# A change to a kernel

A Trainium2 kernel in raw Bass. Each change is traced through the code before it is run; then its result is given, and at the end why.

## The inputs

From the reference program:

~~~python
D_MODEL = 1024
BATCH = 1
SEQ = 256
DEPTH = 1
GRID_W = 64
CTX_LEN = 256
RMS_EPS = 1e-6
N_MOD = 6
NA_HEADS = 8
NA_HEAD_DIM = 64
NA_WIDTH = NA_HEADS * NA_HEAD_DIM
WIN_ROWS = 8
WIN_COLS = 16
NA_QCB = 16
NA_KCB = 32
HG_HEADS = 4
HG_DK = 128
HG_DV = 128
HG_KEY_WIDTH = HG_HEADS * HG_DK
HG_WIDTH = HG_HEADS * HG_DV
HG_CHUNK = 64
GQA_Q_HEADS = 8
GQA_KV_HEADS = 2
GQA_HEAD_DIM = 64
GQA_Q_WIDTH = GQA_Q_HEADS * GQA_HEAD_DIM
GQA_KV_WIDTH = GQA_KV_HEADS * GQA_HEAD_DIM
GQA_BLOCK = 128
ROPE_THETA = 10000.0
N_BRANCHES = 3
BRANCH_W = 512
N_GROUPS = 4
EXPERTS_PER_GROUP = 4
N_EXPERTS = N_GROUPS * EXPERTS_PER_GROUP
TOP_K = 2
EXPERT_HIDDEN = 512
IN_SPLITS = (NA_WIDTH, NA_WIDTH, NA_WIDTH,
             HG_KEY_WIDTH, HG_KEY_WIDTH, HG_KEY_WIDTH, HG_WIDTH, HG_WIDTH,
             GQA_Q_WIDTH, GQA_KV_WIDTH, GQA_KV_WIDTH,
             D_MODEL, D_MODEL, D_MODEL)
kernel_name = 'hybrid_na_hgrn2_gqa_hmoe_dit'
_drawn_inputs = setup_inputs
def setup_inputs(seed: int = 0) -> dict:
    key = jax.random.key(seed)
    ks = iter(jax.random.split(key, 32))
    d = D_MODEL
    def nrm(shape, s):
        return jax.random.normal(next(ks), shape, jnp.float32) * s
    return {
        'x': nrm((BATCH, SEQ, d), 1.0),
        'c': nrm((BATCH, d), 1.0),
        'ctx': nrm((BATCH, CTX_LEN, d), 1.0),
        'c_ctx': nrm((d,), 1.0),
        'w_ada': nrm((DEPTH, d, N_MOD * d), 0.5 * d ** -0.5),
        'b_ada': nrm((DEPTH, N_MOD * d), 0.02),
        'g_mix': 1.0 + nrm((DEPTH, d), 0.1),
        'g_ffn': 1.0 + nrm((DEPTH, d), 0.1),
        'w_in': nrm((DEPTH, d, IN_COLS), d ** -0.5),
        'na_rpb': nrm((DEPTH, NA_HEADS, 2 * WIN_ROWS - 1, 2 * WIN_COLS - 1), 0.1),
        'hg_lb_logits': nrm((DEPTH, 2, HG_KEY_WIDTH), 1.0),
        'hg_norm_g': 1.0 + nrm((DEPTH, HG_DV), 0.1),
        'gqa_qnorm_g': 1.0 + nrm((DEPTH, GQA_HEAD_DIM), 0.1),
        'gqa_knorm_g': 1.0 + nrm((DEPTH, GQA_HEAD_DIM), 0.1),
        'w_branch': nrm((DEPTH, N_BRANCHES, BRANCH_W, d), BRANCH_W ** -0.5),
        'w_out': nrm((DEPTH, d, d), d ** -0.5),
        'w_group_router': nrm((DEPTH, d, N_GROUPS), d ** -0.5),
        'b_group_router': nrm((DEPTH, N_GROUPS), 0.01),
        'w_expert_router': nrm((DEPTH, d, N_EXPERTS), d ** -0.5),
        'b_expert_router': nrm((DEPTH, N_EXPERTS), 0.01),
        'w_exp_gate': nrm((DEPTH, N_EXPERTS, d, EXPERT_HIDDEN), d ** -0.5),
        'w_exp_up': nrm((DEPTH, N_EXPERTS, d, EXPERT_HIDDEN), d ** -0.5),
        'w_exp_down': nrm((DEPTH, N_EXPERTS, EXPERT_HIDDEN, d), EXPERT_HIDDEN ** -0.5),
        'g_final': 1.0 + nrm((d,), 0.1),
    }
def setup_inputs(seed=0):
    import zlib
    import numpy as np
    out = dict(_drawn_inputs(seed))
    spreads = {}
    factors = {'b_ada': 3.642,
     'g_mix': 2.972,
     'na_rpb': 8.0,
     'hg_norm_g': 4.031,
     'gqa_qnorm_g': 8.0,
     'gqa_knorm_g': 8.0,
     'b_group_router': 53.874,
     'b_expert_router': 64.0,
     'g_ffn': 4.481}
    for name, (base, spread) in spreads.items():
        noise = np.random.default_rng([zlib.crc32(name.encode()), seed]).standard_normal(out[name].shape)
        drawn = base * np.exp(spread * noise) if base else spread * noise
        out[name] = jnp.asarray(drawn.astype(out[name].dtype))
    for name, factor in factors.items():
        out[name] = (out[name] * factor).astype(out[name].dtype)
    return out
~~~

## The kernel

This version passes the check below. Parts that the changes do not touch are left out, as marked.

~~~python
import numpy as np
import concourse.bass as bass
from concourse import mybir
from concourse.alu_op_type import AluOpType as ALU
from contextlib import ExitStack
F32 = mybir.dt.float32
I32 = mybir.dt.int32
I8 = mybir.dt.int8
ACT = mybir.ActivationFunctionType
AX = mybir.AxisListType
P = 128
D = 1024
KD = D // P
L = 256
NT = L // P
GRID = 64
ROWS = L // GRID
WR, WC = 8, 16
HD = 64
NH = 8
HGH = 4
NE = 16
NG = 4
EPG = NE // NG
# ... lines 25 to 27 left out
CAP = 64
PAIRS = NE // 2
# ... lines 30 to 32 left out
NEG = -1e30
RB = ROWS + 2
ROUTES = NG + NE
# ... lines 36 to 40 left out
SLOT = 4096
# ... lines 42 to 44 left out
LAST = PAIRS - 1
STORED = LAST * P
# ... lines 47 to 50 left out
MIX_K = KD // MIXES
# ... lines 52 to 68 left out
ROW_GROUPS = (4, 5, 10, 11)
# ... lines 70 to 100 left out
def build(nc, d):
    ctx = ExitStack()
    with ctx:
        TOTAL = 56451
        sb = ctx.enter_context(nc.sbuf_tensor("sb", [P, TOTAL], F32))
        banks = [ctx.enter_context(nc.psum_tensor(f"bank{i}", [P, 512], F32)) for i in range(8)]
# ... lines 107 to 109 left out
        pv_bank = banks[7]
        route_bank = (banks[7], banks[6])
        def at(start, *dims):
            n = int(np.prod(dims))
            v = sb[:, start:start + n]
            if len(dims) == 2:
                v = v.rearrange("p (a b) -> p a b", b=dims[1])
            if len(dims) == 3:
                v = v.rearrange("p (a b c) -> p a b c", b=dims[1], c=dims[2])
            return v
# ... lines 120 to 126 left out
        X = at(A0 + 9216, 8, L)
# ... lines 128 to 145 left out
        C0 = F0 + 8192
        rstd_row = at(C0, 512)
        QR = at(C0 + 1024, 4, L)
        row5 = at(C0 + 1024, D)
        v_hg = at(C0 + 2048, 4, 512)
        x_nat = at(C0 + 2048, NT, D)
        ada_rows = at(C0 + 2048, 2, 512)
        AT = at(C0 + 4096, 4, 512)
# ... lines 154 to 163 left out
        y_sb = at(C0 + 7168, D)
# ... lines 165 to 174 left out
        S_now = [at(C0 + 12288 + 256 * i, NT, P) for i in range(2)]
        y_back = at(5 * SLOT, 2 * NT, D)
        acc, sq_out = at(6 * SLOT, NT, D), (at(6 * SLOT + 2048, 1024), at(6 * SLOT + 3072, 1024))
        normed, xg, g_last = at(7 * SLOT, NT, D), at(7 * SLOT + 2048, NT, 512), at(7 * SLOT + 3072, D)
# ... lines 179 to 181 left out
        def keep(n, *dims):
            v = at(pos[0], *dims) if dims else at(pos[0], n)
            pos[0] += n
            assert pos[0] <= TOTAL, pos[0]
            return v
        small = keep(SMALL)
        def sm(name):
            o, dims = SM[name]
            return small[:, o:o + int(np.prod(dims))] if len(dims) == 1 else at(E0 + o, *dims)
        ident, ones, slots_iota = sm("ident"), sm("ones"), sm("iota")
# ... lines 192 to 209 left out
        r_all = keep(2 * ROUTES, NT, ROUTES)
        r_gm, r_gs, r_sm = keep(2), keep(2), keep(2)
        r_m1, r_m2, r_w1, r_w2, r_d = keep(2), keep(2), keep(2), keep(2), keep(2)
        r_const = keep(ROUTES)
        x1_part, x1_bias = keep(4), keep(2)
# ... lines 215 to 230 stand in the diff
        ada_sum.update({6: at(C0 + 11264, 512), 7: at(C0 + 11776, 512), 8: at(C0 + 12288, 512),
                        9: quarter[:, 0:512]})
        places = [slot[s][:, 2048 * h:2048 * h + 2048] for s in RING_SLOTS for h in range(2)]
        places = [[p[:, 512 * b:512 * b + 512] for b in range(4)]
                  for p in places + [spare.rearrange("p t d -> p (t d)"), tables_half]]
# ... lines 236 to 242 stand in the diff
            return ctx.enter_context(nc.semaphore(name))
        x_in = [sem(f"x_in{i}") for i in range(4)]
# ... lines 245 to 247 left out
        sq_by = {"act": sem("sq_by_act"), "dve": sem("sq_by_dve")}
        c_in, small_in, bias_in, masks_in, xnat_in, glast_in = [sem(n) for n in (
# ... lines 250 to 256 stand in the diff
        out_by = {"act": sem("fill_out_act"), "dve": sem("fill_out_dve")}
        shared_ready, shared_out = sem("shared_ready"), sem("shared_out")
# ... lines 259 to 273 left out
        x1_ready, x1_sum, x1_root, xn_ready = sem("x1_ready"), sem("x1_sum"), sem("x1_root"), sem("xn_ready")
        x1_bias_ready, x1_rec = sem("x1_bias_ready"), sem("x1_rec")
        xT_ready = sem("xT_ready")
        xT_out = {"act": sem("xT_out_act"), "dve": sem("xT_out_dve")}
        shift_ready, shift_sum, const_ready = sem("shift_ready"), sem("shift_sum"), sem("const_ready")
# ... lines 279 to 287 stand in the diff
        y_stored, y_in = sem("y_stored"), [sem(f"y_in{i}") for i in range(2 * NT)]
        gather_ready, h_out = sem("gather_ready"), sem("h_out")
        gate_ready, up_ready, silu_ready = sem("gate_ready"), sem("up_ready"), sem("silu_ready")
        he_ready, turned, heT_ready = sem("he_ready"), sem("hidden_turned"), sem("heT_ready")
        down_ready, y_out = sem("down_ready"), sem("y_out")
# ... lines 293 to 295 left out
        xg_ready, stored = sem("xg_ready"), sem("stored")
        fin_by = {"act": sem("fin_ready_act"), "dve": sem("fin_ready_dve")}
        v_step, p_step, a_step = sem("vector_step"), sem("pool_step"), sem("scalar_step")
# ... lines 299 to 323 left out
        def _(sp):
# ... lines 325 to 347 left out
            for g in range(MIXES):
                sp.dma_start(ada_mix[g].rearrange("p a b -> p (a b)"), d["ada_mix"][g, :, :]).then_inc(mix_in[g], 16)
                cols = slice(1024 * g, 1024 * g + 1024)
# ... lines 351 to 354 left out
            for n, name in enumerate(FRONT):
# ... lines 356 to 365 left out
                cols = SLOT // 2 if name == "gkv" else SLOT
# ... lines 367 to 380 left out
                if name == "gate2":
                    sp.wait_ge(b_ready, 1)
                    sp.dma_start(b_rows, d["b_rows"][:, 0:2, :]).then_inc(brow_in, 16)
                    sp.dma_start(row5.rearrange("p (a b) -> p a b", a=2), d["b_rows"][:, 2:4, :]).then_inc(row5_in, 16)
                    sp.dma_start(x_nat, d["x_nat"]).then_inc(xnat_in, 16)
# ... lines 386 to 419 left out
            sp.wait_ge(up_ready, LAST)
# ... lines 421 to 423 left out
            with sp.If(n_pass > 1):
                with sp.Fori(1, n_pass) as p:
                    with sp.Fori(0, PAIRS) as j:
                        sp.wait_ge(down_ready, (p * PAIRS + j) * 2)
# ... lines 428 to 439 stand in the diff
            steps = [0]
            def link(ins):
                steps[0] += 1
                ins.then_inc(p_step, 1)
                pool.wait_ge(p_step, steps[0])
# ... lines 445 to 448 left out
                pool.tensor_tensor(c_, sm("cos"), gn, ALU.mult)
                last = pool.tensor_tensor(s_, sm("sin"), gs, ALU.mult)
# ... lines 451 to 494 left out
            for n in range(LAST):
                pool.wait_ge(token_rows_ready, 2 * n + 2)
                pool.wait_ge(y_out, 2 * n + 2)
                pool.indirect_dma_start(d["y_rows"][:, :], bass.IndirectOffsetOnAxis(token_rows[:, n:n + 1], 0), y_sb, None,
# ... lines 499 to 509 stand in the diff
        def _(act):
            act.dma_start(cvec, d["cvec"]).then_inc(c_in, 16)
# ... lines 512 to 521 left out
            act.activation(rstd_row, pv_bank[:, :], ACT.Sqrt, bias=sm("eps"), scale=1.0 / D).then_inc(rms_root, 1)
            for g in range(MIXES):
# ... lines 524 to 526 left out
                act.activation(ada_rows[:, g % 2, :], score[g % 2][:, :], ACT.Copy).then_inc(mix_out, 1)
            act.wait_ge(lb_in, 1)
            act.activation(lb_e, lb_e, ACT.Exp).then_inc(lb_ready, 1)
            def fill(n):
                name, i, who = FILLS[n]
                assert who == "act"
                ps = banks[BANK_OF[n]]
                act.wait_ge(fill_ready, n + 1)
                two = ps[:, :].rearrange("p (a b) -> p a b", a=2)
                done = out_by["act"]
                if name in ("ff", "fb"):
                    act.activation(forget[:, :, 4 * (name == "fb") + i, :], two, ACT.Sigmoid).then_inc(done, 1)
                elif name in ("hq", "hg"):
                    raw, sig = (QR, sig_q) if name == "hq" else (bT, sig_g)
                    act.activation(raw[:, 2 * i:2 * i + 2, :], two, ACT.Copy)
                    act.activation(sig[:, 2 * i:2 * i + 2, :], two, ACT.Sigmoid).then_inc(done, 1)
                elif name == "hi":
                    act.activation(v_hg[:, i, :], ps[:, :], ACT.Copy).then_inc(done, 1)
                elif name == "nk":
                    act.activation(na_k[:, i, :], ps[:, :], ACT.Copy).then_inc(done, 1)
                elif name == "nq":
                    act.activation(na_q[:, 2 * i:2 * i + 2, :], two, ACT.Copy, scale=QSCALE).then_inc(done, 1)
                elif name == "nv":
                    if i == 0:
                        act.wait_ge(silu_hg, 2)
                    act.activation(na_v[:, i, :], ps[:, :], ACT.Copy).then_inc(done, 1)
                elif name == "gq":
                    act.activation(gq[:, i, :], ps[:, :], ACT.Copy).then_inc(done, 1)
                elif name == "gkv":
                    act.activation(gkv[:, 2 * i:2 * i + 2, :], two, ACT.Copy).then_inc(done, 1)
                elif name[:4] == "gate":
                    c = 4 * int(name[4:]) + 2 * i
                    if c == 0:
                        act.wait_ge(shared_out, shared_no("s0", 1) + 1)
                    act.activation(gates[:, c:c + 2, :], two, ACT.Copy).then_inc(done, 1)
            def level_keys(v):
                m = 1 << (v - 1)
                act.wait_ge(xy_ready, v + 1)
                dst = k_level.rearrange("p h l -> p (h l)").rearrange("p (b s m) -> p b s m", s=2, m=m)
# ... lines 566 to 583 left out
            for i in range(STEPS):
# ... lines 585 to 592 left out
                if i == G_STEP:
                    act.wait_ge(g_sum, 1)
                    act.activation(g_ms, g_ms, ACT.Sqrt, bias=sm("eps"), scale=1.0 / HD).then_inc(g_root, 1)
# ... lines 596 to 600 left out
            for t in range(NT):
                for i in range(2):
                    u = 2 * t + i
                    cols = slice(512 * i, 512 * i + 512)
# ... lines 605 to 612 left out
                    if i == 0:
                        act.activation(x1_bias[:, t:t + 1], x1_part[:, u:u + 1], ACT.Identity, bias=sm("eps"),
                                       scale=1.0 / D).then_inc(x1_bias_ready, 1)
                act.wait_ge(x1_bias_ready, t + 1)
                act.activation(stat[:, t:t + 1], x1_part[:, u:u + 1], ACT.Sqrt, bias=x1_bias[:, t:t + 1],
                               scale=1.0 / D).then_inc(x1_root, 1)
            act.wait_ge(x1_rec, NT)
            act.wait_ge(xT_ready, 2 * NT)
            act.activation(x_nat[:, 1, :], x_nat[:, 1, :], ACT.Copy, scale=x1_inv[:, 1:2]).then_inc(xn_ready, 1)
            act.wait_ge(gexp_in, 1)
            act.activation(r_eg, r_eg, ACT.Exp).then_inc(gexp_out, 1)
            act.wait_ge(gexp_in, 2)
            act.activation(r_d, r_d, ACT.Exp).then_inc(gexp_out, 1)
            def pair(n):
                act.wait_ge(gate_ready, n + 1)
                act.wait_ge(he_ready, n)
                act.activation(sl, banks[2][:, :], ACT.Silu).then_inc(silu_ready, 1)
                act.wait_ge(turned, n + 1)
                act.wait_ge(down_ready, 2 * n)
# ... lines 632 to 641 stand in the diff
                u = 2 * i + t
                return act.activation(sq_out[i][:, 512 * t:512 * t + 512], acc[:, t, 512 * i:512 * i + 512], ACT.Square,
# ... lines 644 to 656 left out
            for t in range(NT):
# ... lines 658 to 661 left out
                act.activation(stat[:, 2 + t:3 + t], fin_part[:, NT + t:NT + t + 1], ACT.Sqrt, bias=fin_bias[:, t:t + 1],
                               scale=1.0 / D).then_inc(fin_root, 1)
            for t in range(NT):
                act.wait_ge(xg_ready, t + 1)
# ... lines 666 to 682 stand in the diff
                if i == 0:
                    take_slot(g)
                if name in ("fb", "nk"):
                    for k in range(KD):
                        ins = pe.matmul(ps[:, :], lhs(w, k, i * P), hT[:, k, :], start=(k == 0), stop=(k == KD - 1))
                elif name in ("hq", "hg", "nq") or name[:4] == "gate":
                    for c in range(2):
                        for k in range(KD):
                            ins = pe.matmul(ps[:, c * L:(c + 1) * L], lhs(w, k, (2 * i + c) * P), hT[:, k, 0:L],
                                            start=(k == 0), stop=(k == KD - 1))
                elif name in ("hi", "nv", "gq"):
                    for k in range(KD):
                        ins = pe.matmul(ps[:, :], hT[:, k, i * P:(i + 1) * P], w[:, k * 512:(k + 1) * 512],
                                        start=(k == 0), stop=(k == KD - 1))
                elif name == "gkv":
                    for c in range(2):
                        for k in range(KD):
                            t = 2 * i + c
                            ins = pe.matmul(ps[:, c * 256:(c + 1) * 256], hT[:, k, t * P:(t + 1) * P],
                                            w[:, k * 256:(k + 1) * 256], start=(k == 0), stop=(k == KD - 1))
                elif name[:2] == "br":
                    b = int(name[2])
                    src = (aT, bT, cT)[b]
                    for c in range(2):
                        for k in range(4):
# ... lines 708 to 718 stand in the diff
                    pe.sem_inc(w_used, 1)
            def take_shared(n):
# ... lines 721 to 767 left out
            def outputs():
                pe.wait_ge(xy_ready, LEVELS + 2)
                pe.wait_ge(shared_out, shared_no("lev8", 1) + 1)
                for i in range(2):
                    ps = take_shared(shared_no("o", i))
                    for hh in range(2):
                        h = 2 * i + hh
                        for t in range(NT):
                            o = ps[:, hh * L + t * P:hh * L + (t + 1) * P]
                            cols = slice(h * P, (h + 1) * P)
# ... lines 778 to 936 left out
            def keep_warm(n):
                for _ in range(n):
                    pe.matmul(banks[2][:, 0:256], ident, small[:, 0:256], start=True, stop=True)
# ... lines 940 to 949 left out
            def route(t, h):
                if t == 0 and h == 0:
                    pe.wait_ge(const_ready, 1)
                if t == 0:
                    pe.wait_ge(xT_out["dve"], h + 1)
                elif h == 0:
                    pe.wait_ge(xT_out["act"], 1)
                else:
                    pe.wait_ge(xT_out["dve"], 3)
                for c in range(4):
                    k = 4 * h + c
                    ins = pe.matmul(route_bank[t][:, 0:ROUTES], xT[t][h][:, c, :], sm("router")[:, k, 0:ROUTES],
                                    start=(k == 0), stop=(k == KD - 1))
# ... lines 963 to 990 stand in the diff
                    pe.wait_ge(h_out, 2 * n)
                for i in halves:
                    for c in range(4):
                        for t in range(NT):
                            ins = pe.matmul(banks[i][:, c * P:(c + 1) * P], x_nat[:, t, (4 * i + c) * P:(4 * i + c + 1) * P],
                                            S[:, t, :], start=(t == 0), stop=(t == NT - 1))
# ... lines 997 to 1006 stand in the diff
                return lambda k, e: places[(2 * (q + k // 4) + e) % LAP][k % 4]
            def whole(m, o=0):
                return lambda k, e: slot[PASS_SLOTS[m][e]][:, o + k * 512:o + (k + 1) * 512]
            def take_half(q):
# ... lines 1011 to 1018 stand in the diff
                        take_half(q + k // 4)
                    if n is not None and k % 4 == 0:
                        pe.wait_ge(h_out, 2 * n + (k // 4 + 1))
                    for e in range(2):
                        ins = pe.matmul(bank[e * CAP:(e + 1) * CAP, :], lhsT[:, k, e * CAP:(e + 1) * CAP], weights_at(k, e),
# ... lines 1024 to 1029 left out
            def gate(n, weights_at, q=None):
                pe.wait_ge(silu_ready, n)
                two_experts(banks[2], weights_at, KD, h_sb, q=q, n=n).then_inc(gate_ready, 1)
            def up(n, weights_at, q=None):
                pe.wait_ge(he_ready, n)
                two_experts(banks[3], weights_at, KD, h_sb, q=q).then_inc(up_ready, 1)
# ... lines 1036 to 1041 left out
            def down(n, i, weights_at, q=None):
                if i == 0:
                    pe.wait_ge(heT_ready, n + 1)
                    pe.wait_ge(y_out, 2 * n)
                two_experts(banks[4 + i], weights_at, KH, heT, q=q).then_inc(down_ready, 1)
            def turn_weighted(n):
                pe.wait_ge(weighted, n - (LAST - 1))
                pe.wait_ge(cutT_ready, n - LAST)
# ... lines 1050 to 1052 left out
            def scatter(n, halves=range(2)):
                pe.wait_ge(cutT_ready, n - (LAST - 1))
                for i in halves:
                    pe.wait_ge(y_out, 2 * n + (i + 1))
# ... lines 1057 to 1063 stand in the diff
                if n < LAST:
                    tokens_of_slots(n, S_now[n % 2])
                if n < LAST:
                    gather(n + 1, S_now[(n + 1) % 2], (0,))
# ... lines 1068 to 1077 left out
            with pe.If(n_pass > 1):
                with pe.Fori(1, n_pass) as p:
                    with pe.Fori(0, PAIRS) as j:
                        n = p * PAIRS + j
                        pe.wait_ge(scat_out, (n - LAST) * 4)
# ... lines 1083 to 1095 left out
        def _(dve):
            steps = [0]
            def link(ins):
                steps[0] += 1
                ins.then_inc(v_step, 1)
                dve.wait_ge(v_step, steps[0])
# ... lines 1102 to 1111 left out
            def add_ada(g):
                n = shared_no("ada", g)
                ps = shared_wait(n)
                if g in ROW_GROUPS:
# ... lines 1116 to 1118 left out
                    dst = row2[:, 512 * r:512 * r + 512]
                    dve.tensor_tensor(dst, ps[:, :], b_rows[:, r, :], ALU.add).then_inc(shared_out, 1)
                else:
                    parts, dst = ps[:, :].rearrange("p (c q) -> p c q", c=4), mod[:, 4 * g:4 * g + 4, 0]
# ... lines 1123 to 1125 left out
            for g in range(MIXES):
                ks = slice(MIX_K * g, MIX_K * g + MIX_K)
# ... lines 1128 to 1253 left out
                dve.scalar_tensor_tensor(out=bT, in0=o_sb, scalar=sm("hg_g"), in1=bT, op0=ALU.mult, op1=ALU.mult)\
# ... lines 1255 to 1285 left out
            def values_out(k):
                dve.wait_ge(pv_ready, 4 * (k + 1))
                dst = (aT if k < 2 else cT)[:, :, (k % 2) * P:(k % 2 + 1) * P]
# ... lines 1289 to 1314 left out
            link(dve.tensor_tensor(A_ffn, A_ffn, sm("g_ffn"), ALU.mult))
# ... lines 1316 to 1337 left out
            dve.tensor_tensor(r_const, r_const, sm("router_b"), ALU.add).then_inc(const_ready, 1)
            dve.wait_ge(xnat_in, 16)
            def residual(n):
                i, t = int(FILLS[n][0][3]), FILLS[n][1]
                cols = slice(512 * i, 512 * i + 512)
                dve.wait_ge(fill_ready, n + 1)
                dve.tensor_tensor(spare[:, t, cols], banks[BANK_OF[n]][:, :], row2[:, cols], ALU.mult).then_inc(dve_out, 1)
                dve.wait_ge(dve_out, emptied(n)[1])
                dve.tensor_tensor(x_nat[:, t, cols], x_nat[:, t, cols], spare[:, t, cols], ALU.add).then_inc(x1_ready, 1)
# ... lines 1347 to 1349 left out
            def rstd(t):
                dve.wait_ge(x1_root, t + 1)
                dve.reciprocal(x1_inv[:, t:t + 1], stat[:, t:t + 1]).then_inc(x1_rec, 1)
                dve.wait_ge(x1_rec, t + 1)
            def logits(t):
                dve.wait_ge(router_ready, t + 1)
                return dve.scalar_tensor_tensor(out=r_all[:, t, :], in0=route_bank[t][:, 0:ROUTES],
                                                scalar=x1_inv[:, t:t + 1], in1=r_const, op0=ALU.mult, op1=ALU.add)
            first_out = fill_no("out0")
# ... lines 1359 to 1412 stand in the diff
                link(dve.tensor_scalar(r_w1, r_d, 1.0, None, ALU.add))
                link(dve.tensor_tensor(r_w1, r_w1, r_gs, ALU.mult))
                link(dve.reciprocal(r_w1, r_w1))
                link(dve.tensor_tensor(r_w2, r_w1, r_d, ALU.mult))
            def weighted_choices():
                dve.tensor_tensor(oh1, oh1, wide(r_w1, NE), ALU.mult)
# ... lines 1419 to 1432 stand in the diff
                iota = slots_iota.unsqueeze(1).unsqueeze(1).broadcast_to([P, NT, 2, CAP])
                dve.tensor_tensor(dst.rearrange("p t (e c) -> p t e c", c=CAP), iota, experts_of(posm, j),
                                  ALU.is_equal).then_inc(cut_ready, 1)
            def weigh(src, n, j):
                dve.wait_ge(cut_ready, n + 1)
# ... lines 1438 to 1444 stand in the diff
                    dve.wait_ge(gather_ready, 2 * n + (i + 1))
                    for c in range(4):
                        k = 4 * i + c
                        ins = dve.tensor_scalar(h_sb[:, k, :], banks[i][:, c * P:(c + 1) * P], A_ffn[:, k:k + 1],
                                                mod[:, 3 * KD + k, 0:1], ALU.mult, ALU.add)
                    ins.then_inc(h_out, 1)
            def gated(n):
# ... lines 1452 to 1454 left out
                dve.tensor_tensor(he, sl, banks[3][:, :], ALU.mult).then_inc(he_ready, 1)
            def turned_out(n):
                dve.wait_ge(turn_ready, n - (LAST - 1))
                dve.tensor_copy(ST_now, banks[7][:, 0:NT * P].rearrange("p (t c) -> p t c", t=NT)).then_inc(cutT_ready, 1)
# ... lines 1459 to 1461 left out
            def scattered(n, halves=range(2)):
                for i in halves:
                    for t in range(NT):
                        dve.wait_ge(scat_ready, 4 * (n - LAST) + (2 * i + t + 1))
                        y = acc[:, t, 512 * i:512 * i + 512]
                        ins = dve.tensor_tensor(y, y, banks[(0, 1, 7, 2)[2 * i + t]][:, :], ALU.add)
                        ins.then_inc(scat_out, 1)
            def rows_of_tokens(n):
# ... lines 1470 to 1495 stand in the diff
            dve.wait_ge(row5_in, 16)
            for i in range(2):
                dve.wait_ge(row5_ready, i + 1)
                part = row5[:, 512 * i:512 * i + 512]
                dve.tensor_tensor(part, part, banks[4 + i][:, :], ALU.add).then_inc(row5_out, 1)
# ... lines 1501 to 1513 left out
            for t in range(NT):
                dve.tensor_scalar(acc[:, t, :], x_nat[:, t, :], stat[:, t:t + 1], None, ALU.mult)
            dve.drain()
            dve.sem_inc(acc_ready, 1)
            gated(LAST)
# ... lines 1519 to 1526 stand in the diff
            dve.drain()
            scaled_tokens()
# ... lines 1529 to 1548 left out
            for t in range(NT):
# ... lines 1550 to 1552 left out
                dve.scalar_tensor_tensor(out=normed[:, t, 512:1024], in0=acc[:, t, 512:1024], scalar=stat[:, 2 + t:3 + t],
                                         in1=g_last[:, 512:1024], op0=ALU.mult, op1=ALU.mult).then_inc(fin_by["dve"], 1)
SM = {}
# ... lines 1556 to 1562 stand in the diff
    SMALL += int(np.prod(_dims))
SMALL_FIRST = SM["ones"][0]
def columns(v):
    return v.reshape(-1, P).T
def shape_constants():
    f = np.float32
    i = np.arange(P)
    rank = np.arange(NE, 0, -1, dtype=f)
# ... lines 1571 to 1575 left out
    cos = np.concatenate([np.cos(ang)] * 2, axis=-1).reshape(NT, P, HD).transpose(1, 0, 2)
    sin = np.concatenate([-np.sin(ang), np.sin(ang)], axis=-1).reshape(NT, P, HD).transpose(1, 0, 2)
    return {
        "ident": np.eye(P, dtype=f), "ones": np.ones((P, P), f),
        "upto": (i[:, None] <= i[None, :]).astype(f),
# ... lines 1581 to 1587 stand in the diff
    out = np.zeros((P, LEVELS - 1, P), np.int8)
    for v in range(LEVELS - 1):
# ... lines 1590 to 1594 left out
def bias_layout(rpb):
    col = np.arange(GRID)
# ... lines 1597 to 1612 left out
def kernel(**inputs):
# ... lines 1614 to 1619 left out
    part = {}
# ... lines 1621 to 1623 left out
        part[name] = w_in[:, at_:at_ + n]
# ... lines 1625 to 1684 left out
~~~

## The check

Each version is built for the chip and then run in the instruction-level simulator with its race detector on. The run must end, and the outputs must be finite and agree with the reference within bounds. A version can fail by a data race, a semaphore race, a deadlock, NaN or inf, wrong values, a read of memory that it has not written, or a refusal by the build. The simulator fills memory that was never written with NaN and refuses most reads of bytes that still belong to an earlier tile. The race detector takes semaphore waits and drains, with what follows from them, as order. Queue order serves between TensorE's matmuls and transposes, except in the row-tile case below; on another engine it does not order a compute instruction's write after an earlier compute instruction's read, whatever the distance. It also counts as data races, when nothing orders them, two engines on one PSUM bank and 32-partition quadrant, reads included; two matmuls from different row tiles of one tiling mode into one bank and quadrant; and two Pool instructions in which different Q7 cores both read or both write the same 16 partitions, the cores being counted from each operand's start partition. A wait on an engine's compute instruction covers its earlier compute instructions. Most reads of SBUF or PSUM bytes last written under another tensor's name are refused, padding included.

## Change 1, to the kernel above

~~~diff
--- before.py
+++ after.py
@@ -215,16 +215,15 @@
         r_t, r_sel, r_eg = keep(8, NT, NG), keep(8, NT, NG), keep(8, NT, NG)
         r_em, r_et = keep(32, NT, NE), keep(32, NT, NE)
         oh1, oh2 = keep(32, NT, NE), keep(32, NT, NE)
-        member, comb, posm = keep(32, NT, NE), keep(32, NT, NE), keep(32, NT, NE)
+        member, posm = keep(32, NT, NE), keep(32, NT, NE)
         count, over = keep(1), keep(3)
         passes_f = keep(1)
-        slot_of, slot_ok = keep(32, NT, NE), keep(4)
-        slot_at, slot_w = keep(4), keep(4)
+        slot_weight = keep(LAST)
         SW_now, ST_now = at(C0 + 6144, NT, P), at(C0 + 6144 + NT * P, NT, P)
         x1_inv = keep(2)
         spare = keep(NT * D, NT, D)
         xT = [[at(C0 + 6144, 4, P), at(C0 + 6656, 4, P)],
-              [at(C0 + 12288, 4, P), at(C0 + 5120, 4, P)]]
+              [at(C0 + 5632, 4, P), at(C0 + 5120, 4, P)]]
         ada_part = [spare[:, i, :] for i in range(2)]
         ada_sum = {g: at(F0 + 4096 + 512 * i, 512) for i, g in enumerate(ROW_GROUPS)}
         ada_sum.update({10: at(C0, 512), 11: at(C0 + 512, 512)})
@@ -236,7 +235,8 @@
         places.append([q[:, 512 * b:512 * b + 512] for q in (at(C0 + 4096, SLOT // 4), quarter) for b in range(2)])
         fin_part, fin_bias = keep(4), keep(2)
         token_rows = ctx.enter_context(nc.sbuf_tensor("token_rows", [P, LAST], I32))
-        token_of = keep(NT * NE, NT, NE)
+        token_weight = keep(2 * NT * NE, NT, 2 * NE)
+        token_of, comb = [token_weight.rearrange("p t (e k) -> p t e k", k=2)[:, :, :, k] for k in range(2)]
         masks = ctx.enter_context(nc.sbuf_tensor("masks", [P, LEVELS - 1, P], I8))
         passes = ctx.enter_context(nc.sbuf_tensor("passes", [1, 1], I32))
         def sem(name):
@@ -250,7 +250,7 @@
             "c_in", "small_in", "bias_in", "masks_in", "xnat_in", "glast_in")]
         w_in_ = [sem(f"weights_in{i}") for i in range(FSLOTS)]
         place_in = [sem(f"place_in{i}") for i in range(LAP)]
-        pass_in = [[sem(f"pass_in{m}{e}") for e in range(2)] for m in range(3)]
+        pass_in = [sem(f"pass_in{m}") for m in range(3)]
         w_used = sem("weights_used")
         ada_in, ada_part_used, ada_summed = [sem("ada_in0"), sem("ada_in1")], sem("ada_part_used"), sem("ada_summed")
         fill_ready = sem("fill_ready")
@@ -279,9 +279,10 @@
         router_ready, gexp_in, gexp_out = sem("router_ready"), sem("gexp_in"), sem("gexp_out")
         member_ready, pos_ready, passes_ready = sem("member_ready"), sem("pos_ready"), sem("passes_ready")
         choice_ready = sem("choice_ready")
+        first_cut, xn_first = sem("first_tile_cut"), sem("xn_first")
         token_of_ready, token_sum, token_rows_ready = sem("token_of_ready"), sem("token_sum"), sem("token_rows_ready")
         rows_cleared = sem("rows_cleared")
-        acc_ready, rows_weighted, pool_rows = sem("acc_ready"), sem("rows_weighted"), sem("pool_rows")
+        acc_ready, pool_rows = sem("acc_ready"), sem("pool_rows")
         cut_ready = sem("cut_for_gather")
         weighted, turn_ready, cutT_ready = sem("weighted_slots"), sem("slots_turned"), sem("cut_for_scatter")
         first_blocks_used, half_used = sem("first_blocks_used"), sem("half_used")
@@ -428,12 +429,11 @@
                         for m in range(3):
                             for e in range(2):
                                 sp.dma_start(slot[PASS_SLOTS[m][e]], d["expert_w"][bass.ds(j * 6 + (3 * e + m), 1), :, :]
-                                             .rearrange("a p n -> p (a n)")).then_inc(pass_in[m][e], 16)
-            for i in (1, 0):
-                for t in range(NT):
-                    cols = slice(512 * i, 512 * i + 512)
-                    sp.wait_ge(fin_by["act" if i == 0 else "dve"], t + 1)
-                    sp.dma_start(d["out"][t * P:t * P + P, cols], normed[:, t, cols]).then_inc(stored, 16)
+                                             .rearrange("a p n -> p (a n)")).then_inc(pass_in[m], 16)
+            for t, i in ((0, 1), (0, 0), (1, 1)):
+                cols = slice(512 * i, 512 * i + 512)
+                sp.wait_ge(fin_by["act" if i == 0 else "dve"], t + 1)
+                sp.dma_start(d["out"][t * P:t * P + P, cols], normed[:, t, cols]).then_inc(stored, 16)
             sp.wait_ge(stored, 16 * 2 * NT)
         @block.gpsimd
         def _(pool):
@@ -499,11 +499,11 @@
                                         bounds_check=2 * L - 1, oob_is_err=False).then_inc(y_stored, 16)
             pool.wait_ge(up_ready, LAST)
             pool.wait_ge(y_stored, 16 * LAST)
-            for q in range(2 * NT):
+            for q in (1, 0, NT, NT + 1):
                 pool.dma_start(y_back[:, q, :], d["y_rows"][q * P:q * P + P, :]).then_inc(y_in[q], 16)
             pool.wait_ge(acc_ready, 1)
             for q in (1, NT + 1):
-                pool.wait_ge(rows_weighted, q // NT + 1)
+                pool.wait_ge(y_in[q], 16)
                 pool.tensor_tensor(acc[:, 1, :], acc[:, 1, :], y_back[:, q, :], ALU.add).then_inc(pool_rows, 1)
                 pool.wait_ge(pool_rows, q // NT + 1)
         @block.scalar
@@ -632,10 +632,6 @@
                 act.activation(heT, banks[6][:, :].rearrange("p (a b) -> p a b", b=P), ACT.Copy).then_inc(heT_ready, 1)
             for n in range(PAIRS):
                 pair(n)
-            act.wait_ge(acc_ready, 1)
-            for q in (1, NT + 1):
-                act.wait_ge(y_in[q], 16)
-                act.activation(y_back[:, q, :], y_back[:, q, :], ACT.Copy, scale=slot_w[:, q:q + 1]).then_inc(rows_weighted, 1)
             act.wait_ge(passes_ready, 2)
             n_pass = act.value_load(passes[0:1, 0:1], min_val=1, max_val=MAXPASS)
             def squares(t, i):
@@ -666,17 +662,19 @@
                 act.wait_ge(fin_rec, t + 1)
                 act.activation(normed[:, t, 0:512], xg[:, t, :], ACT.Copy, scale=stat[:, 2 + t:3 + t])\
                    .then_inc(fin_by["act"], 1)
+            act.wait_ge(fin_by["act"], NT)
+            act.dma_start(d["out"][P:2 * P, 0:512], normed[:, 1, 0:512]).then_inc(stored, 16)
         @block.tensor
         def _(pe):
             def take_slot(n):
                 pe.wait_ge(w_in_[SLOT_OF[n]], 16 * len([m for m in earlier(n) + [n] if m]))
             def lhs(w, k, c, width=512):
                 return w[:, k * width + c:k * width + c + P]
-            def fill(n):
+            def fill(n, ks=range(KD)):
                 name, i, _ = FILLS[n]
                 ps = banks[BANK_OF[n]]
                 before = [m for m in range(n) if BANK_OF[m] == BANK_OF[n]]
-                if before:
+                if before and ks[0] == 0:
                     wait_emptied(pe, before[-1])
                 g = FRONT.index(name)
                 w = slot[SLOT_OF[g]]
@@ -708,11 +706,13 @@
                             ins = pe.matmul(ps[:, c * L:(c + 1) * L], lhs(w, k, (2 * i + c) * P, D), src[:, k, :],
                                             start=(k == 0), stop=(k == 3))
                 elif name[:3] == "out":
-                    for k in range(KD):
+                    for k in ks:
                         if name == "out0" and i == 0 and k % 2 == 0:
                             pe.wait_ge(out_by["dve"], 8 + k // 2 + 1)
                         ins = pe.matmul(ps[:, :], yT[:, k, i * P:(i + 1) * P], w[:, k * 512:(k + 1) * 512],
                                         start=(k == 0), stop=(k == KD - 1))
+                if ks[-1] < KD - 1:
+                    return
                 ins.then_inc(fill_ready, 1)
                 if name not in [f[0] for f in FILLS[n + 1:]]:
                     pe.wait_ge(fill_ready, n + 1)
@@ -963,28 +963,45 @@
                 if h == 1:
                     ins.then_inc(router_ready, 1)
             first_out = fill_no("out0")
-            for n in range(first_out, first_out + 3):
+            for n in range(first_out, first_out + 2):
                 fill(n)
+            fill(first_out + 2, range(0, 4))
             turn_tokens(0, 0)
             turn_tokens(0, 1)
-            fill(first_out + 3)
+            fill(first_out + 2, range(4, KD))
+            route(0, 0)
+            route(0, 1)
+            fill(first_out + 3, range(0, 6))
+            pe.wait_ge(member_ready, 1)
+            pe.matmul(pv_bank[:, 256:272], sm("upto"), member[:, 0, :], start=True, stop=True).then_inc(pos_ready, 1)
+            fill(first_out + 3, range(6, KD))
             turn_tokens(1, 0)
-            route(0, 0)
+            keep_warm(1)
             turn_tokens(1, 1)
-            route(0, 1)
             route(1, 0)
             route(1, 1)
             for i, g in enumerate(POOLED[LOOP_SUMS:]):
                 pe.wait_ge(ada_summed, LOOP_SUMS + i + 1)
                 pe.matmul(banks[4 + i][:, :], ones, ada_sum[g], start=True, stop=True).then_inc(row5_ready, 1)
-            keep_warm(2)
-            pe.wait_ge(member_ready, 1)
-            pe.matmul(pv_bank[:, 256:288], sm("upto"), member.rearrange("p t n -> p (t n)"), start=True, stop=False)
+            def gather_first(t):
+                for i in range(2):
+                    for c in range(4):
+                        ins = pe.matmul(banks[i][:, c * P:(c + 1) * P], x_nat[:, t, (4 * i + c) * P:(4 * i + c + 1) * P],
+                                        S_now[0][:, t, :], start=(t == 0 and c == 0), stop=(t == NT - 1 and c == 3))
+                    if t == NT - 1:
+                        ins.then_inc(gather_ready, 1)
+            pe.wait_ge(xn_first, 1)
+            pe.wait_ge(first_cut, 1)
+            gather_first(0)
+            pe.wait_ge(member_ready, 2)
+            pe.matmul(pv_bank[:, 272:288], sm("upto"), member[:, 1, :], start=True, stop=False)
             pe.matmul(pv_bank[:, 272:288], ones, member[:, 0, :], start=False, stop=True).then_inc(pos_ready, 1)
             for t in range(NT):
                 ins = pe.matmul(score[1][:, 288:304], ones, member[:, t, :], start=(t == 0), stop=(t == NT - 1))
             ins.then_inc(pos_ready, 1)
-            pe.wait_ge(xn_ready, NT)
+            pe.wait_ge(xn_ready, 1)
+            pe.wait_ge(cut_ready, 1)
+            gather_first(1)
             def gather(n, S, halves=range(2)):
                 if 0 in halves:
                     pe.wait_ge(cut_ready, n + 1)
@@ -997,10 +1014,11 @@
                     ins.then_inc(gather_ready, 1)
             def tokens_of_slots(n, S):
                 pe.wait_ge(token_of_ready, 1)
+                pe.wait_ge(choice_ready, 1)
                 if n:
                     pe.wait_ge(token_rows_ready, 2 * n)
                 for t in range(NT):
-                    ins = pe.matmul(banks[7][:, 384 + 2 * n:386 + 2 * n], S[:, t, :], token_of[:, t, 2 * n:2 * n + 2],
+                    ins = pe.matmul(banks[7][:, 384 + 4 * n:388 + 4 * n], S[:, t, :], token_weight[:, t, 4 * n:4 * n + 4],
                                     start=(t == 0), stop=(t == NT - 1))
                 ins.then_inc(token_sum, 1)
             def ring(q):
@@ -1011,8 +1029,7 @@
                 for u in (2 * q, 2 * q + 1):
                     pe.wait_ge(place_in[u % LAP], landed(u))
             def retake(m, n):
-                for e in range(2):
-                    pe.wait_ge(pass_in[m][e], n * 16 - 16 * LAST)
+                pe.wait_ge(pass_in[m], n * 32 - 32 * LAST)
             def two_experts(bank, weights_at, parts, lhsT, q=None, n=None):
                 for k in range(parts):
                     if q is not None and k % 4 == 0:
@@ -1057,7 +1074,6 @@
                     for t in range(NT):
                         pe.matmul(banks[(0, 1, 7, 2)[2 * i + t]][:, :], ST_now[:, t, :], y_sb[:, i * 512:(i + 1) * 512],
                                   start=True, stop=True).then_inc(scat_ready, 1)
-            gather(0, S_now[0])
             for n in range(PAIRS):
                 gate(n, ring(6 * n), 6 * n)
                 up(n, ring(6 * n + 2), 6 * n + 2)
@@ -1359,54 +1375,57 @@
             residual(first_out)
             residual(first_out + 1)
             rstd(0)
-            residual(first_out + 2)
             tokens_out(0, 0)
             tokens_out(0, 1)
+            residual(first_out + 2)
+            def first_best(dst, x, best, weight, tmp, tmp_max):
+                link(dve.scalar_tensor_tensor(out=tmp, in0=x, scalar=best, in1=weight, op0=ALU.is_equal, op1=ALU.mult))
+                link(dve.tensor_reduce(tmp_max, tmp, AX.X, ALU.max))
+                link(dve.tensor_scalar(dst, tmp, tmp_max, None, ALU.is_equal))
+            def choose(t):
+                col = slice(t, t + 1)
+                g, e, em = r_all[:, t, 0:NG], r_all[:, t, NG:ROUTES], r_em[:, t, :]
+                link(dve.tensor_reduce(r_gm[:, col], g, AX.X, ALU.max))
+                first_best(r_sel[:, t, :], g, r_gm[:, col], sm("rank")[:, NE - NG:NE], r_t[:, t, :], r_sm[:, col])
+                link(dve.tensor_scalar(r_t[:, t, :], r_sel[:, t, :], -1.0, -NEG, ALU.add, ALU.mult))
+                outside = r_t[:, t, :].unsqueeze(2).broadcast_to([P, NG, EPG])
+                link(dve.tensor_tensor(em.rearrange("p (g e) -> p g e", g=NG), e.rearrange("p (g e) -> p g e", g=NG),
+                                       outside, ALU.add))
+                link(dve.tensor_reduce(r_m1[:, col], em, AX.X, ALU.max))
+                first_best(oh1[:, t, :], em, r_m1[:, col], sm("rank"), r_et[:, t, :], r_sm[:, col])
+                link(dve.scalar_tensor_tensor(out=em, in0=oh1[:, t, :], scalar=3 * NEG, in1=em, op0=ALU.mult, op1=ALU.add))
+                link(dve.tensor_reduce(r_m2[:, col], em, AX.X, ALU.max))
+                first_best(oh2[:, t, :], em, r_m2[:, col], sm("rank"), r_et[:, t, :], r_sm[:, col])
+                dve.tensor_tensor(member[:, t, :], oh1[:, t, :], oh2[:, t, :], ALU.add).then_inc(member_ready, 1)
+            def positions(t):
+                dve.wait_ge(pos_ready, t + 1)
+                dve.wait_ge(member_ready, t + 1)
+                link(dve.tensor_tensor(posm[:, t, :], pv_bank[:, 256 + NE * t:256 + NE * t + NE], member[:, t, :], ALU.mult))
+            def cut_first(t):
+                return dve.tensor_tensor(S_now[0][:, t, :].rearrange("p (e c) -> p e c", c=CAP),
+                                         slots_iota.unsqueeze(1).broadcast_to([P, 2, CAP]),
+                                         posm[:, t, 0:2].unsqueeze(2).broadcast_to([P, 2, CAP]), ALU.is_equal)
+            def wide(v, n):
+                return v.unsqueeze(2).broadcast_to([P, NT, n])
+            dve.wait_ge(const_ready, 1)
+            link(logits(0))
+            choose(0)
+            dve.tensor_scalar(x_nat[:, 0, :], x_nat[:, 0, :], x1_inv[:, 0:1], None, ALU.mult).then_inc(xn_first, 1)
+            positions(0)
+            cut_first(0).then_inc(first_cut, 1)
             residual(first_out + 3)
-            dve.tensor_scalar(x_nat[:, 0, :], x_nat[:, 0, :], x1_inv[:, 0:1], None, ALU.mult).then_inc(xn_ready, 1)
             tokens_out(1, 1)
             rstd(1)
-            dve.wait_ge(const_ready, 1)
-            logits(0)
             link(logits(1))
-            def wide(v, n):
-                return v.unsqueeze(2).broadcast_to([P, NT, n])
-            def first_best(dst, x, best, weight, tmp, tmp_max, n):
-                for t in range(NT):
-                    ins = dve.scalar_tensor_tensor(out=tmp[:, t, :], in0=x[:, t, :], scalar=best[:, t:t + 1], in1=weight,
-                                                   op0=ALU.is_equal, op1=ALU.mult)
-                link(ins)
-                link(dve.tensor_reduce(tmp_max, tmp, AX.X, ALU.max))
-                link(dve.tensor_tensor(dst, tmp, wide(tmp_max, n), ALU.is_equal))
-            r_g, r_e = r_all[:, :, 0:NG], r_all[:, :, NG:ROUTES]
-            link(dve.tensor_reduce(r_gm, r_g, AX.X, ALU.max))
-            dve.tensor_tensor(r_eg, r_g, wide(r_gm, NG), ALU.subtract).then_inc(gexp_in, 1)
-            first_best(r_sel, r_g, r_gm, sm("rank")[:, NE - NG:NE], r_t, r_sm, NG)
-            link(dve.tensor_scalar(r_t, r_sel, -1.0, -NEG, ALU.add, ALU.mult))
-            outside = r_t.unsqueeze(3).broadcast_to([P, NT, NG, EPG])
-            link(dve.tensor_tensor(r_em.rearrange("p t (g e) -> p t g e", g=NG), r_e.rearrange("p t (g e) -> p t g e", g=NG),
-                                   outside, ALU.add))
-            link(dve.tensor_reduce(r_m1, r_em, AX.X, ALU.max))
-            first_best(oh1, r_em, r_m1, sm("rank"), r_et, r_sm, NE)
-            link(dve.scalar_tensor_tensor(out=r_em, in0=oh1, scalar=3 * NEG, in1=r_em, op0=ALU.mult, op1=ALU.add))
-            link(dve.tensor_reduce(r_m2, r_em, AX.X, ALU.max))
+            choose(1)
+            dve.tensor_tensor(r_eg, r_all[:, :, 0:NG], wide(r_gm, NG), ALU.subtract).then_inc(gexp_in, 1)
             dve.tensor_tensor(r_d, r_m2, r_m1, ALU.subtract).then_inc(gexp_in, 1)
-            first_best(oh2, r_em, r_m2, sm("rank"), r_et, r_sm, NE)
-            dve.tensor_tensor(member, oh1, oh2, ALU.add).then_inc(member_ready, 1)
+            positions(1)
+            cut_first(1).then_inc(cut_ready, 1)
             def choices():
-                for j, oh in enumerate((oh1, oh2)):
-                    link(dve.tensor_tensor(r_et, oh, slot_of, ALU.mult))
-                    link(dve.tensor_reduce(slot_at[:, NT * j:NT * j + NT], r_et, AX.X, ALU.add))
-                    link(dve.tensor_tensor(r_et, oh, posm, ALU.mult))
-                    link(dve.tensor_reduce(slot_ok[:, NT * j:NT * j + NT], r_et, AX.X, ALU.add))
-                link(dve.tensor_scalar(slot_ok, slot_ok, float(CAP + 1), None, ALU.is_lt))
-                link(dve.tensor_scalar(slot_w, slot_at, float(STORED), None, ALU.is_lt))
-                link(dve.tensor_tensor(slot_ok, slot_ok, slot_w, ALU.mult))
                 dve.scalar_tensor_tensor(out=token_of, in0=oh2, scalar=float(L),
                                          in1=sm("token").unsqueeze(2).broadcast_to([P, NT, NE]), op0=ALU.mult, op1=ALU.add)\
                    .then_inc(token_of_ready, 1)
-                link(dve.tensor_tensor(slot_w[:, 0:NT], slot_ok[:, 0:NT], r_w1, ALU.mult))
-                link(dve.tensor_tensor(slot_w[:, NT:2 * NT], slot_ok[:, NT:2 * NT], r_w2, ALU.mult))
             def weights():
                 dve.wait_ge(gexp_out, 2)
                 link(dve.tensor_reduce(r_gs, r_eg, AX.X, ALU.add))
@@ -1419,14 +1438,11 @@
                 link(dve.tensor_tensor(oh2, oh2, wide(r_w2, NE), ALU.mult))
                 dve.tensor_tensor(comb, oh1, oh2, ALU.add).then_inc(choice_ready, 1)
             def count_passes():
-                dve.wait_ge(pos_ready, 2)
+                dve.wait_ge(pos_ready, NT + 1)
                 link(dve.tensor_reduce(count, score[1][:, 288:304], AX.X, ALU.max))
                 link(dve.tensor_scalar(over, sm("limits"), count, None, ALU.is_lt))
                 link(dve.tensor_reduce(passes_f, over, AX.X, ALU.add))
                 dve.tensor_scalar(passes[0:1, 0:1], passes_f[0:1, :], 1.0, None, ALU.add).then_inc(passes_ready, 2)
-            dve.wait_ge(pos_ready, 1)
-            dve.wait_ge(member_ready, 1)
-            link(dve.tensor_tensor(posm, pv_bank[:, 256:288].rearrange("p (t n) -> p t n", t=NT), member, ALU.mult))
             def experts_of(v, j):
                 return v[:, :, bass.ds(2 * j, 2)].unsqueeze(3).broadcast_to([P, NT, 2, CAP])
             def select(dst, j):
@@ -1438,7 +1454,6 @@
                 dve.tensor_tensor(SW_now.rearrange("p t (e c) -> p t e c", c=CAP),
                                   src.rearrange("p t (e c) -> p t e c", c=CAP), experts_of(comb, j), ALU.mult)\
                    .then_inc(weighted, 1)
-            select(S_now[0], 0)
             def modulate(n):
                 dve.wait_ge(up_ready, n)
                 for i in range(2):
@@ -1470,26 +1485,32 @@
                 dve.wait_ge(token_sum, n + 1)
                 for e in range(2):
                     part = slice(e * CAP, (e + 1) * CAP)
-                    dve.tensor_scalar(token_rows[part, n:n + 1], banks[7][part, 384 + 2 * n + e:385 + 2 * n + e], 1024.0, None,
+                    o = 384 + 4 * n + 2 * e
+                    dve.tensor_scalar(token_rows[part, n:n + 1], banks[7][part, o:o + 1], 1024.0, None,
                                       ALU.add).then_inc(token_rows_ready, 1)
+                    ins = dve.tensor_copy(slot_weight[part, n:n + 1], banks[7][part, o + 1:o + 2])
+                link(ins)
             def experts_out(n, halves=range(2)):
                 if isinstance(n, int):
                     dve.wait_ge(y_stored, 16 * n)
                 for i in halves:
                     dve.wait_ge(down_ready, 2 * n + (i + 1))
                     cols = slice(512 * i, 512 * i + 512)
-                    dve.tensor_tensor(y_sb[:, cols], banks[4 + i][:, :], row5[:, cols], ALU.mult).then_inc(y_out, 1)
+                    if isinstance(n, int) and n < LAST:
+                        ins = dve.scalar_tensor_tensor(out=y_sb[:, cols], in0=banks[4 + i][:, :], scalar=slot_weight[:, n:n + 1],
+                                                       in1=row5[:, cols], op0=ALU.mult, op1=ALU.mult)
+                    else:
+                        ins = dve.tensor_tensor(y_sb[:, cols], banks[4 + i][:, :], row5[:, cols], ALU.mult)
+                    ins.then_inc(y_out, 1)
             def gathered_back(q):
                 dve.wait_ge(y_in[q], 16)
                 t = q % NT
-                dve.scalar_tensor_tensor(out=acc[:, t, :], in0=y_back[:, q, :], scalar=slot_w[:, q:q + 1],
-                                         in1=acc[:, t, :], op0=ALU.mult, op1=ALU.add)
+                dve.tensor_tensor(acc[:, t, :], acc[:, t, :], y_back[:, q, :], ALU.add)
                 dve.drain()
             select(S_now[1], 1)
             weights()
             modulate(0)
             count_passes()
-            link(dve.tensor_tensor(slot_of, posm, sm("first_slot").unsqueeze(1).broadcast_to([P, NT, NE]), ALU.add))
             choices()
             weighted_choices()
             dve.wait_ge(choice_ready, 1)
@@ -1519,8 +1540,8 @@
             turned_out(LAST)
             experts_out(LAST, (0,))
             gathered_back(0)
+            gathered_back(NT)
             experts_out(LAST, (1,))
-            gathered_back(NT)
             dve.wait_ge(pool_rows, 2)
             scattered(LAST)
             dve.wait_ge(glast_in, 16)
@@ -1556,7 +1577,7 @@
 SMALL = 0
 for _name, *_dims in (("ident", P), ("eps", 1), ("b_ada", 48), ("g_mix", KD),
                       ("ones", P), ("upto", P), ("iota", CAP), ("limits", MAXPASS - 1),
-                      ("rank", NE), ("first_slot", NE), ("token", NT), ("g_ffn", KD), ("lb", 8), ("hg_g", 1),
+                      ("rank", NE), ("token", NT), ("g_ffn", KD), ("lb", 8), ("hg_g", 1),
                       ("router_b", ROUTES), ("gqn", HD), ("gqn_swapped", HD), ("gkn", HD), ("gkn_swapped", HD),
                       ("router", KD, 32), ("cos", NT, HD), ("sin", NT, HD)):
     SM[_name] = (SMALL, _dims)
@@ -1581,7 +1602,7 @@
         "iota": np.tile(np.arange(1, CAP + 1, dtype=f), (P, 1)),
         "eps": np.full((P, 1), EPS, f),
         "limits": np.tile(np.arange(1, MAXPASS, dtype=f) * CAP, (P, 1)),
-        "rank": np.tile(rank, (P, 1)), "first_slot": np.tile(np.arange(NE, dtype=f) * CAP - 1, (P, 1)), "token": (i[:, None] + P * np.arange(NT)[None, :] - 1024).astype(f), "cos": cos.astype(f), "sin": sin.astype(f),
+        "rank": np.tile(rank, (P, 1)), "token": (i[:, None] + P * np.arange(NT)[None, :] - 1024).astype(f), "cos": cos.astype(f), "sin": sin.astype(f),
     }
 def level_masks():
     i = np.arange(P)
~~~

### Trace

1. The diff, in order.
- Buffers: `comb` and `token_of` become interleaved views of `token_weight`. `slot_of`, `slot_ok`, `slot_at` and `slot_w` go, and `slot_weight` comes. `xT[1][0]` moves to `C0 + 5632`.
- Semaphores: `pass_in` is one per m. `first_cut` and `xn_first` are new, and `rows_weighted` is gone.
- SP stores three output blocks and ACT stores the fourth.
- Pool reorders the `y_back` loads and waits on `y_in`. ACT's weighting of `y_back` is removed.
- PE: `fill` takes `ks`; routing, positions and the first gather are split per tile; the `tokens_of_slots` matmul is four columns wide; `retake` counts 32s.
- DVE: `choose(t)`, `positions(t)` and `cut_first(t)` work per tile. `choices` is cut to one instruction. `rows_of_tokens` copies the weight. `experts_out` multiplies by it, and `gathered_back` is a plain add.
- Constants: `first_slot` is dropped from the table and from the dict.

2. `pass_in[m]`: can a wait be met by the wrong increments? Two DMAs give 32 per trip. At n = 8, `n * 32 - 32 * LAST` is 256 - 224 = 32, so both must be complete. The next trip's loads wait `down_ready` at 18 (n = 9), after all three matrices of n = 8 are used. At n = 9 the wait is 64. Closed.

3. Output: ACT waits `fin_by["act"]` at 2 before its DMA of `normed[:, 1, 0:512]`. SP stores (0,1), (0,0), (1,1), and its last wait is 64, the total of four DMAs on both queues. Closed.

4. Split fills: `fill(first_out + 2, range(0, 4))` returns before the increment, and k = 4..7 continue with `start` false. `ks[0] == 0` keeps the bank wait once. The third fill's increment precedes `route(0, ...)`. PE then waits `member_ready` 1 inside the fourth fill. DVE reaches `choose(0)` after `residual(first_out + 2)`, `tokens_out(0, ...)` and `logits(0)`, none of which needs the fourth fill. No cycle there.

5. Bank 7: PE writes `pv_bank[:, 256:272]` after `member_ready` 1, hence after the linked `logits(0)` has read the bank. The second tile waits `member_ready` 2, after the linked `positions(0)`. `start=True` on 272:288 clears the bank's bits, as the Trainium skill's PSUM page says, but 256:272 takes no further accumulation, so its data stands. Then `ones` adds on 272:288, whose bit is set. `pos_ready` runs 1, 2, 3, and `count_passes` waits 3. Closed.

6. First gather: for each of banks 0 and 1, `start` is true only at t = 0, c = 0. The bits of the other columns are clear, so c = 1..3 overwrite, and t = 1 accumulates. PE reads `x_nat[:, 0]` after `xn_first` and `S_now[0][:, 0]` after `first_cut`. For t = 1 it waits `xn_ready` 1 and `cut_ready` 1. Could DVE still be in `residual(first_out + 3)` on a bank it writes? `route(1, 1)` waits `xT_out["dve"]` at 3, downstream of DVE's tile 1 work. Reasonably closed; the bodies of `turn_tokens` and `tokens_out` are left out.

7. Token and weight matmul: columns 4n..4n+3 are (token, weight) for experts 2n and 2n+1. For n = 6 the output is 408:412, within 512 columns. `o = 384 + 4n + 2e` picks expert e's pair on its 64 partitions, and both halves of `slot_weight` are written before use. An empty slot gives token sum 0, hence row 1024, above the bound 2L - 1 = 511. `comb` is awaited by `choice_ready`. Values agree with the old weighting, provided the rows not written are zero; the clearing itself is left out.

8. `rows_of_tokens`: the second `tensor_copy` reads bank 7 after the increment that PE's next `tokens_of_slots` awaits. Is that open? `link(ins)` holds later DVE increments behind it, and PE takes `he_ready` and `h_out` from DVE in between. The loop order on DVE is left out, so this stays a weak suspicion.

9. `choices` and what the removed links closed. The main line runs `choices()` and then `weighted_choices()`. The new `choices` is only `dve.scalar_tensor_tensor(out=token_of, in0=oh2, ...)` with `.then_inc(token_of_ready, 1)`, and no DVE wait on `token_of_ready` is printed. Next comes `dve.tensor_tensor(oh1, oh1, wide(r_w1, NE), ALU.mult)` without a wait, then `link(dve.tensor_tensor(oh2, oh2, wide(r_w2, NE), ALU.mult))`. That last instruction writes all 32 words of `oh2`, which the first one reads.
Is there a wait between them? `link` waits after issuing its instruction, so it does not protect the instruction it wraps. The old code had two links after the `token_of` instruction, on `slot_w[:, 0:NT]` and `slot_w[:, NT:2 * NT]`. Their `v_step` waits covered the earlier read, and both are deleted.
Do earlier waits help? The links in `weights()` and the `passes_ready` increment in `count_passes` come before the read. `dve.wait_ge(choice_ready, 1)` comes after the write.
By the check, DVE queue order does not order a write after an earlier read, whatever the distance. The Trainium skill's VectorE page likewise says that its DRAIN is a start-to-start gap, not a data-visibility fence. So the read of `oh2` and the write of `oh2` are unordered on every schedule.

10. Remaining places. `choose(t)` links each producer, and `member`'s read of `oh1` and `oh2` is covered by the `member_ready` wait in `positions`. `r_et` and `r_sm` are rewritten only behind links. Pool's add on `acc[:, 1]` and DVE's on `acc[:, 0]` touch different columns, and `y_in[q]` is awaited by each reader. `gathered_back` drains. These close.

11. Weighing. No deadlock or value fault is found; the layout and the semaphore totals agree. The one certain fault is step 9: the removal of the slot arithmetic took away the waits between `token_of`'s read of `oh2` and its in-place scaling, in straight-line code that always runs. The race detector should report a data race there, ahead of the possible one in step 8.

Verdict before the run: it fails with a data race (chance of passing: 9 in 100).

### Result

The version failed with a data race.

~~~text
PsumBankConflict: PSUM bank conflict (core 0): PE WRITE(bank7) and the earlier DVE READ(bank7) both use PSUM bank 7, partitions 64-95, and nothing orders them: the earlier instruction is DVE instruction #403 and engine PE is only synchronized with DVE instructions through #402.
Prior Instruction I-4346 : DVE TensorCopy out=[dt.float32@sb_set+3666715:[[56451, 64], [1, 1]]] in=[dt.float32@bank7_set+33155:[[512, 64], [1, 1]]]  update:S[vector_step]++1
Current Instruction I-2811 :  PE Matmult wait:S[token_rows_ready]>=2 out=[dt.float32@bank7_set+388:[[512, 128], [1, 4]]] in=[dt.float32@sb_set+55918:[[56451, 128], [1, 4]], dt.float32@sb_set+49408:[[56451, 128], [1, 128]]] start_tensor_calc=True stop_tensor_calc=False tile_size=(128, 128) tile_position=(0, 0) 
~~~

## Trying a fix

Step 8 found it: DVE #403, the `TensorCopy` at bank 7 column 387 (n = 0, e = 1), follows the increment to 2 that PE's write at 388 awaits. A repair can put each copy before its counted `tensor_scalar`. Step 9's `oh2` read needs a wait too.

~~~diff
--- before.py
+++ after.py
@@ -1427,4 +1427,5 @@
                                          in1=sm("token").unsqueeze(2).broadcast_to([P, NT, NE]), op0=ALU.mult, op1=ALU.add)\
                    .then_inc(token_of_ready, 1)
+                dve.wait_ge(token_of_ready, 1)
             def weights():
                 dve.wait_ge(gexp_out, 2)
@@ -1487,8 +1488,7 @@
                     part = slice(e * CAP, (e + 1) * CAP)
                     o = 384 + 4 * n + 2 * e
+                    link(dve.tensor_copy(slot_weight[part, n:n + 1], banks[7][part, o + 1:o + 2]))
                     dve.tensor_scalar(token_rows[part, n:n + 1], banks[7][part, o:o + 1], 1024.0, None,
                                       ALU.add).then_inc(token_rows_ready, 1)
-                    ins = dve.tensor_copy(slot_weight[part, n:n + 1], banks[7][part, o + 1:o + 2])
-                link(ins)
             def experts_out(n, halves=range(2)):
                 if isinstance(n, int):
~~~

The last bank 7 read of each pair now carries the second `token_rows_ready` increment, so PE's wait covers both copies, and each copy is still linked before `experts_out` reads `slot_weight`. The wait on `token_of_ready` follows its own increment, so it cannot block, and it orders the read of `oh2` before the scaling. Totals of the named semaphores stay. The main risk is a later fault in the tail or in a left-out line that the early stop hid. Chance of passing: 77 in 100.

The patched version passed the check.

The run confirms that the `rows_of_tokens` reordering cures the bank 7 conflict; it was not run on a chip. No part of the change is given up, but DVE now waits twice per pair, once before each `token_rows_ready` increment, where one wait would do. "Step 9's `oh2` read needs a wait too" is not shown by the runs: neither reported a race there, and none tested that wait alone.

## Why change 1 failed

The deciding rule comes from the check: a wait on an engine's compute instruction covers that instruction and its earlier compute instructions, not a later one, and two engines on one bank and quadrant must be ordered even where their columns differ. Before the change, the increment PE awaits sat on the last read of bank 7 in the function.

The Trainium skill's PSUM page says that TensorE writing one bank and quadrant at the same time as VectorE reads it raises `PSUM_COLLISION`, and that the read mostly gets wrong data, so a chip is exposed too.

The trace in hindsight. The outcome was reached by a wrong cause: step 9 decided the verdict, and step 8 held the real pair.

Step 8: "`link(ins)` holds later DVE increments behind it" was taken as partial cover, and the step ended in "a weak suspicion". None of the `he_ready` and `h_out` waits that it offered as cover reaches past the copy: the message shows PE synchronized only up to the instruction before it.

Step 9: no wait is printed between the read and the write of `oh2`, but the runs do not bear out a race there. The first run's PE matmul stands behind the waits on `choice_ready` and `token_rows_ready`, so the read and the scaling of `oh2` had already gone by, and no race on them was reported. The patched version puts a wait between the two, so its pass does not show whether one was needed. The VectorE page warning that the step cites concerns a read after a write, not a write after a read.

Step 11: "The one certain fault is step 9" is not borne out either, and the order it gives to the two faults is false: the detector reported the pair of step 8.

To carry over. When a PSUM read is added beside one that already signals another engine, check that the semaphore increment that the other engine awaits sits on the last read of that bank, on a later compute instruction of the same engine, or behind a wait or drain of that engine that covers the read, since a same-engine wait placed after that increment does not hold the other engine.
